# A change to a kernel

A Trainium2 kernel in raw Bass. Each change is traced through the code before it is run; then its result is given, and at the end why.

## The inputs

From the reference program:

~~~python
D_MODEL = 1024
BATCH = 1
SEQ = 256
DEPTH = 1
NORM_EPS = 1e-6
RWKV_HEAD = 64
RWKV_HEADS = D_MODEL // RWKV_HEAD
RWKV_DIM = RWKV_HEADS * RWKV_HEAD
DECAY_LORA = 64
ICLR_LORA = 64
GATE_LORA = 160
GN_EPS = 64e-5
RWKV_SPLIT = (RWKV_DIM, RWKV_DIM, RWKV_DIM, DECAY_LORA, ICLR_LORA, GATE_LORA)
RWKV_COLS = sum(RWKV_SPLIT)
NSA_HEAD = 64
NSA_HEADS = D_MODEL // NSA_HEAD
NSA_GROUPS = 4
NSA_HPG = NSA_HEADS // NSA_GROUPS
NSA_KV = NSA_GROUPS * NSA_HEAD
CMP_BLOCK = 32
CMP_STRIDE = 16
CMP_HIDDEN = 128
SLC_BLOCK = 64
N_SELECT = 16
WINDOW = 512
Q_BLOCK = 128
NSA_SPLIT = (NSA_HEADS * NSA_HEAD,) + (NSA_KV,) * 6 + (3 * NSA_HEADS,)
NSA_COLS = sum(NSA_SPLIT)
GATE_COLS = 2 * D_MODEL
IN_COLS = RWKV_COLS + NSA_COLS + GATE_COLS
D_FF = ((8 * D_MODEL // 3 + 255) // 256) * 256
CONV_W = 3
NEG_INF = -1e30
TINY = 1e-30
FORCE = 1e9
DEPTH_2 = 2
BLOCK = 128
EPS = 1e-6
HEAD_DIM = 64
SB_HEADS = 8
SW_HEADS = 8
SW_KV_HEADS = 2
SW_GROUP = SW_HEADS // SW_KV_HEADS
def setup_inputs(seed=0):
    out = dict(first_inputs(seed))
    for name, value in second_inputs(seed + 1).items():
        if name != "x":
            out[name + "_2"] = value
    return out
def setup_inputs(seed=0):
    import zlib
    import numpy as np
    out = dict(_drawn_inputs(seed))
    spreads = {}
    factors = {'rwkv_ln_b': 3.568,
     'cmp_pos_k': 8.0,
     'ffn_conv_b': 3.046,
     'attn_norm_2': 6.861,
     'ffn_norm_2': 4.414,
     'even_sinks_2': 8.0,
     'mla_q_norm_2': 8.0,
     'mla_kv_norm_2': 8.0,
     'final_norm_2': 2.842}
    for name, (base, spread) in spreads.items():
        noise = np.random.default_rng([zlib.crc32(name.encode()), seed]).standard_normal(out[name].shape)
        drawn = base * np.exp(spread * noise) if base else spread * noise
        out[name] = __import__('jax').numpy.asarray(drawn.astype(out[name].dtype))
    for name, factor in factors.items():
        out[name] = (out[name] * factor).astype(out[name].dtype)
    return out
~~~

## The kernel

This version passes the check below. Parts that the changes do not touch are left out, as marked.

~~~python
from contextlib import ExitStack
import math
import numpy as np
import concourse.bass as bass
from concourse import mybir
F32 = mybir.dt.float32
F32R = mybir.dt.float32r
I32 = mybir.dt.int32
ALU = mybir.AluOpType
ACT = mybir.ActivationFunctionType
AX = mybir.AxisListType.X
P = 128
S = 256
D = 1024
KT = D // P
NB = S // P
HD = 64
H = D // HD
PAIRS = H // 2
CH = 64
NC = S // CH
GROUPS = 4
HPG = H // GROUPS
N_CMP = (S - 32) // 16 + 1
SB_HEADS = 8
SW_HEADS = 8
Q_RANK, KV_RANK, ROPE = 384, 256, 32
F_FF = 2816
FT = F_FF // P
RING = 4
UNIT = 2048
# ... lines 32 to 34 left out
C_DECAY = math.exp(-0.5)
SCALE = HD ** -0.5
MLA_SCALE = (HD + ROPE) ** -0.5
KEYS = P + S
PLAN = [("lora", 1), ("rwkv", 16), ("nsa_q", 4), ("nsa_k", 4), ("nsa_v", 2), ("cmp", 2),
# ... lines 40 to 46 stand in the diff
for _name, _n in PLAN:
    U[_name] = N_UNITS
    N_UNITS += _n
CONST = [("ident", 128), ("headsum", 128), ("ones", 128), ("chunk", 256), ("tri", 128),
# ... lines 51 to 62 left out
N_SMALL = 0
# ... lines 64 to 71 left out
def build(nc, ins, out):
    weights, aux_d, const_d, small_d, rows_d, swbias_d, x_d, pos_d = ins
    with ExitStack() as ctx:
        def sb(name, shape, dt=F32):
            return ctx.enter_context(nc.sbuf_tensor(name, shape, dt))
        def sem(name):
            return ctx.enter_context(nc.semaphore(name))
        ps = [ctx.enter_context(nc.psum_tensor(f"ps{i}", [P, 512], F32)) for i in range(8)]
# ... lines 80 to 84 left out
        stat = sb("stat", [P, 20])
# ... lines 86 to 93 left out
            ring = region.enter_context(nc.sbuf_tensor("ring", [P, RING, UNIT], F32))
# ... lines 95 to 97 left out
            arena = region.enter_context(nc.sbuf_tensor("arena", [P, ARENA], F32))
        with ExitStack() as region:
# ... lines 100 to 104 left out
            region.enter_context(nc.sbuf_tensor("below_late", [P, LATE - 4 * UNIT], F32))
            late_r = region.enter_context(nc.sbuf_tensor("late_r", [P, 3, UNIT], F32R))
        sb("below_arena", [P, RING * UNIT + 3 * KT * S])
        w_hi, w_lo = sb("w_hi", [P, 2, UNIT], F32R), sb("w_lo", [P, 2, UNIT], F32R)
        h_hi, h_lo = sb("h_hi", [P, KT, S], F32R), sb("h_lo", [P, KT, S], F32R)
        a_hi, a_lo = sb("a_hi", [P, FT, S], F32R), sb("a_lo", [P, FT, S], F32R)
        top = [0]
        def carve(*shape):
            n = int(np.prod(shape))
            a = arena[:, top[0]:top[0] + n]
            top[0] += n
            assert top[0] <= ARENA, top[0]
            if len(shape) == 1:
                return a
            names = "abcd"[:len(shape)]
            pat = f"p ({' '.join(names)}) -> p {' '.join(names)}"
            return a.rearrange(pat, **{k: v for k, v in zip(names, shape)})
        def const(name):
            return cst[:, CO[name][0]:CO[name][1]]
        def small(name):
            return sml[:, SO[name][0]:SO[name][1]]
        ident = const("ident")
        headsum = const("headsum")
        ones = const("ones")
# ... lines 129 to 161 left out
        BK = carve(NC, 2, CH)
        AR = carve(NC, 2, CH)
        LR = [carve(2, NC, 2 * CH).rearrange("p h c (w t) -> p h c w t", w=2) for _ in range(2)]
        GR = [carve(NC, 2, CH) for _ in range(2)]
        SUV = [carve(NC, 2, CH) for _ in range(2)]
        BKT = [carve(NC, 2, CH) for _ in range(2)]
# ... lines 168 to 171 left out
        PQ = [carve(2, NC, CH) for _ in range(2)]
# ... lines 173 to 176 left out
        top[0] = first_top
# ... lines 178 to 194 left out
        top[0] = 4 * UNIT + 2 * (KT + FT) * S
# ... lines 196 to 198 left out
        top[0] = 4 * UNIT + 2 * KT * S
        qa, ka, qb = carve(8, S), carve(8, S), carve(8, S)
        kb = carve(2, S)
        va = carve(NB, 512)
        vb = carve(NB, P)
        swb = carve(8, S)
        beta = [carve(KEYS) for _ in range(2)]
        rest = [carve(KEYS) for _ in range(2)]
        left = [carve(KEYS + 2) for _ in range(2)]
# ... lines 208 to 216 stand in the diff
        unit_done = sem("unit_done")
        params_in = sem("params_in")
        x_in, ident_in, cst_in, first_sq, hT_ready, first_xn = map(sem, (
            "x_in", "ident_in", "cst_in", "first_sq", "hT_ready", "first_xn"))
        row_in = sem("row_in")
        phase = sem("phase")
        out_done = sem("out_done")
        phases = {}
        def phase_end(e):
            phases[id(e)] = phases.get(id(e), 0) + 1
            e.drain().then_inc(phase, 1)
            e.wait_ge(phase, 4 * phases[id(e)])
        def arrived(e, u, i=0, step=RING):
            assert step == RING
            e.wait_ge(slot_full[u % RING], 16 * (u // RING + 1) + 16 * i)
        norms = ["mix", "ffn0", "attn1", "ffn1", "attn2", "ffn2"]
        sq_ready = sem("sq_ready")
        root_ready = sem("root_ready")
        xn_ready = sem("xn_ready")
        tr_ready = sem("tr_ready")
        rows_mm, x_ready, row_sq, row_rstd, post_sq, post_rstd, xn_dve, xn_act, xT_mm, hi_out, lo_out = map(sem, (
# ... lines 238 to 240 left out
        lora_mm, lora_free, gates_tanh, lora_mix, lora_tanh, lora_ready, aux_in, eps_ready = map(sem, (
            "lora_mm", "lora_free", "gates_tanh", "lora_mix", "lora_tanh", "lora_ready", "aux_in", "eps_ready"))
        zrk_ready, zs_ready, mixed, kk2_ready, cum_ready, exp_ready, rk_ready, nrm_ready, bkar_ready = map(sem, (
# ... lines 244 to 263 left out
        b_staged, s_mm, max_ready, p_ready, t_mm, pt_ready, o_mm = map(sem, (
            "b_staged", "s_mm", "max_ready", "p_ready", "t_mm", "pt_ready", "o_mm"))
        gb_done, gb_ready, m_ready = map(sem, (
            "gb_done", "gb_ready", "m_ready"))
        ff_copied, ff_conv, ff_silu, ff_act = map(sem, (
            "ff_copied", "ff_conv", "ff_silu", "ff_act"))
        g_hi_ready, g_lo_ready, oa_ready, m_hi_ready, m_lo_ready = map(sem, (
            "g_hi_ready", "g_lo_ready", "oa_ready", "m_hi_ready", "m_lo_ready"))
        one_hi_p, one_hi_d, one_lo_d, one_lo_e = map(sem, (
            "one_hi_p", "one_hi_d", "one_lo_d", "one_lo_e"))
        w_hi_d, w_hi_p, w_lo_d, w_lo_p, h_hi_ready, act_split = map(sem, (
            "w_hi_d", "w_hi_p", "w_lo_d", "w_lo_p", "h_hi_ready", "act_split"))
        FU = FT + FT // 2
# ... lines 277 to 286 left out
            return ONE + 2 <= m < ONE + 10
        def pool_units(m):
            return sum(map(by_pool, range(m + 1)))
        def one_pair(m, k):
# ... lines 291 to 297 stand in the diff
        odd_first = (U["even_f"], U["mla_down"])
        def half_of(u0, m):
            return (m + (u0 in odd_first)) % 2
        def in_steps(e, step, tail=None):
# ... lines 302 to 306 left out
                        tail(j - 1, i)
            step(FT - 1, 0)
            if tail:
                tail(FT - 2, 0)
# ... lines 311 to 319 stand in the diff
        NSA0 = HEAD0
        a_scores, a_sig, a_max, a_exp, a_rec, a_w, a_p, a_t, a_pt, a_o, att_hi, att_lo = map(sem, (
            "a_scores", "a_sig", "a_max", "a_exp", "a_rec", "a_w", "a_p", "a_t", "a_pt", "a_o", "att_hi", "att_lo"))
        probs = [sc[:, 0, :], sc[:, 1, :], b_st[:, 0, :]]
        block = ctx.enter_context(nc.Block())
        @block.sync
        def _(sp):
# ... lines 327 to 329 left out
            for u in range(RING):
                sp.dma_start(ring[:, u, :], weights[u]).then_inc(slot_full[u], 16)
# ... lines 332 to 334 left out
            with sp.Fori(1, groups) as i:
                for j in range(RING):
                    sp.wait_ge(unit_done, i * RING + (j - RING + 1))
                    sp.dma_start(ring[:, j, :], weights[i * RING + j]).then_inc(slot_full[j], 16)
            for u in range(groups * RING, N_UNITS):
                sp.wait_ge(unit_done, u - RING + 1)
                sp.dma_start(ring[:, u % RING, :], weights[u]).then_inc(slot_full[u % RING], 16)
# ... lines 342 to 346 left out
        def _(pe):
# ... lines 348 to 437 left out
            def split_product(dst, pairs, first=True, last=True, before=None):
                for n, (l, r) in enumerate(pairs):
                    for a, b in ((0, 0), (0, 1), (1, 0)):
                        if before is not None and a == b:
                            before(n)
                        m = pe.matmul(dst, l[a], r[b], start=first and n == 0 and a == b,
                                      stop=last and n == len(pairs) - 1 and a == 1)
                return m
# ... lines 446 to 471 left out
            def unit_split(name, m):
                pe.wait_ge(w_lo_d, SPLIT[name] + m + 1)
                pe.wait_ge(w_lo_p, SPLIT[name] + m + 1)
            def split_f_unit(bank, name, m, before=None):
                unit_split(name, m)
                w = [t[:].rearrange("p s (k c) -> p s k c", k=KT) for t in (w_hi, w_lo)]
                for tile in range(2):
                    ins = split_product(bank[:, tile * S:(tile + 1) * S],
# ... lines 480 to 482 left out
                ins.then_inc(unit_done, 1)
            def out_rows(name, p0):
                w = [t[:].rearrange("p s (k c) -> p s k c", k=2) for t in (w_hi, w_lo)]
                for kt in range(KT):
                    for b in range(NB):
                        for hf in range(2):
                            if b == 0 and hf == 0:
                                pe.wait_ge(att_lo, p0 + kt + 1)
                                unit_split(name, kt // 2)
                            m = split_product(ps[4 + 2 * b + hf][:],
                                              [([t[:, kt, b * P:(b + 1) * P] for t in (h_hi, h_lo)],
                                                [t[:, kt // 2 % 2, kt % 2, hf * 512:(hf + 1) * 512] for t in w])],
                                              first=kt == 0, last=kt == KT - 1)
                            if kt == KT - 1:
                                m.then_inc(rows_mm, 1)
                            if kt % 2 and b and hf and kt < KT - 1:
# ... lines 499 to 511 stand in the diff
                        p_ready_of(s - 2)
                        if s >= 3:
                            pe.wait_ge(a_pt, t - 2)
                        for kt in range(3):
                            m = pe.transpose(ps[2][:, kt * P:(kt + 1) * P], probs[(s - 2) % 3][:, kt * P:(kt + 1) * P],
                                             ident)
                        m.then_inc(a_t, 1)
                    if s >= 6:
                        next(fill, None)
                    if s >= 3:
                        h = s - 3
                        pe.wait_ge(a_pt, t0 + h + 1)
                        if h % 2 == 0 and t0 + h >= 2:
                            pe.wait_ge(att_lo, (t0 + h) // 2)
                        o = ps[3][h % 2 * HD:(h % 2 + 1) * HD, 0:S]
                        pe.matmul(o, values(h, 0), pT[:, h % 2, 0:S], start=True, stop=False)
                        m = pe.matmul(o[:, P:S], values(h, 1), pT[:, h % 2, S:KEYS], start=False, stop=True)
                        if h % 2:
                            m.then_inc(a_o, 1)
                for _ in fill:
                    pass
# ... lines 533 to 934 left out
            def even_p(s):
                if s < SB_HEADS:
                    pe.wait_ge(a_w, s + 1)
                else:
                    pe.wait_ge(a_p, s - SB_HEADS + 1)
            def even_values(s, kt):
                if s < SB_HEADS:
                    return va[:, kt, s * HD:(s + 1) * HD]
                return vb[:, kt, (s - SB_HEADS) // 4 * HD:((s - SB_HEADS) // 4 + 1) * HD]
            heads_pipeline(0, even_scores, even_bank_free, even_p, even_values, out_rows("even_out", 0))
            normed(2)
            ffn_up(U["up1"], 1)
            ffn_down(1)
# ... lines 948 to 1006 stand in the diff
        @block.scalar
        def _(act):
            def high_half(m, first):
# ... lines 1010 to 1020 left out
            def take_mixer(n):
                act.wait_ge(unit_done, U["gate_b"] + n + 1)
                dst, f = (gbT, ACT.Tanh) if n < 4 else (mT, ACT.Copy)
                act.activation(dst[:, 2 * (n % 4):2 * (n % 4) + 2, :].rearrange("p a t -> p (a t)"), ps[6 + n % 2][:], f,
                               scale=0.5 if n < 4 else 1.0).then_inc(gb_done, 1)
# ... lines 1026 to 1035 left out
            def square_post(n_post):
                for q in range(4):
                    act.wait_ge(rows_mm, 4 * n_post + q + 1)
                    act.activation(xn[:, q // 2, (q % 2) * 512:(q % 2 + 1) * 512], ps[4 + q][:], ACT.Square,
                                   scale=1.0 / 32, accum_out=stat[:, 8 + q:9 + q]).then_inc(post_sq, 1)
            def square_x(r):
                for q in range(4):
                    act.wait_ge(x_ready, 4 * r + q + 1)
                    act.activation(xn[:, q // 2, (q % 2) * 512:(q % 2 + 1) * 512],
                                   x[:, q // 2, (q % 2) * 512:(q % 2 + 1) * 512], ACT.Square,
                                   scale=1.0 / 32, accum_out=stat[:, 12 + q:13 + q]).then_inc(row_sq, 1)
            def boundary(r, u_next, gain, n_post=None):
# ... lines 1048 to 1053 left out
                act.activation(xn[:, 1, 512:D], x[:, 1, 512:D], ACT.Copy,
                               scale=stat[:, 5:6]).then_inc(xn_act, 1)
# ... lines 1056 to 1068 left out
            def split_unit(u0, m, i=0):
                arrived(act, u0 + m, i)
                act.activation(w_hi[:, half_of(u0, m), WH:], ring[:, (u0 + m) % RING, WH:],
                               ACT.Copy).then_inc(w_hi_p, 1)
                act.activation(w_hi[:, half_of(u0, m), 0:WH], ring[:, (u0 + m) % RING, 0:WH],
                               ACT.Copy).then_inc(w_hi_d, 1)
# ... lines 1075 to 1083 left out
            def softmax_scale(t, j):
                act.wait_ge(a_rec, t + 1)
                act.activation(probs[j][:, 0:P], probs[j][:, 0:P], ACT.Copy, scale=am[:, j, 10:11])
                act.activation(probs[j][:, P:KEYS], probs[j][:, P:KEYS], ACT.Copy,
                               scale=am[:, j, 11:12]).then_inc(a_p, 1)
# ... lines 1089 to 1097 stand in the diff
                    split_unit(u0, m)
            def ffn_units(u0, body, tail=None):
                def step(j, i):
                    act.wait_ge(unit_done, u0 + 4 * i + j + 1)
                    split_unit(u0, j + 2, i)
# ... lines 1103 to 1107 left out
            def ffn_conv(u0):
# ... lines 1109 to 1111 left out
                def body(j, i):
                    act.wait_ge(ff_act, 4 + 4 * i + j - 1)
                    for a in range(2):
                        p = conv_p[:, 4 * i + j, 4 * a:4 * a + 4]
                        ins = act.activation(uc[j % 2][:, a, :], ps[j % 4][:, a * S:(a + 1) * S], ACT.Identity,
                                             scale=p[:, 2:3], bias=p[:, 3:4])
                    ins.then_inc(ff_copied, 1)
                ffn_units(u0, body, tail=silu)
            def ffn_silu(u0, n_ffn):
                def body(j, i):
                    act.wait_ge(ff_act, 4 + n_ffn * FT + 4 * i + j - 1)
# ... lines 1123 to 1133 left out
            for q in range(4):
                act.wait_ge(hT_ready, q + 1)
                for k in (2 * q, 2 * q + 1):
                    m = act.activation(g_hi[:, k, :], ps[4 + q][:, (k % 2) * S:(k % 2 + 1) * S], ACT.Copy,
                                       scale=small("g_mix")[:, k:k + 1])
# ... lines 1139 to 1314 left out
            for m in range(7):
                act.wait_ge(unit_done, U["even_f"] + m + 1)
                split_unit(U["even_f"], m + 2)
                src = ps[m % 2][0:HD, :].rearrange("p (a t) -> p a t", a=2)
                dst = (qa, qa, ka, ka, qb, qb, kb)[m]
                if m < 6:
                    act.activation(dst[0:HD, 4 * (m % 2):4 * (m % 2) + 4:2, :], src, ACT.Copy,
                                   scale=1.0 if m in (2, 3) else SCALE).then_inc(e_lo, 1)
                else:
                    act.activation(kb[0:HD, 0, :], src[:, 0, :], ACT.Copy).then_inc(e_lo, 1)
# ... lines 1325 to 1328 left out
            for s in range(H + 3):
                out_weights(U["even_out"], s)
                if s < SB_HEADS:
# ... lines 1332 to 1335 left out
                    act.activation(rest[s % 2], ps[s % 2][:, 0:KEYS], ACT.Sigmoid, scale=-1.0).then_inc(a_sig, 1)
# ... lines 1337 to 1342 left out
                    act.wait_ge(a_t, s - 1)
                    act.activation(pT[:, s % 2, :], ps[2][:, 0:KEYS], ACT.Copy).then_inc(a_pt, 1)
                if s >= 3 and s % 2 == 0:
                    out_high((s - 4) // 2)
# ... lines 1347 to 1384 stand in the diff
                    out_high(KT + (s - 4) // 2)
            boundary(4, U["up2"], small("g_ffn2")[:, KT:2 * KT])
            ffn_silu(U["up2"], 2)
            square_x(5)
        @block.vector
        def _(dve):
            def attention(N, n0, finish, sink=None, middle=None):
                for s in range(N + 2):
                    if s < N:
# ... lines 1394 to 1397 left out
                        else:
                            dve.wait_ge(b_staged, n0 + s // 2 + 1)
                            dve.sem_inc(apart, 1)
                            for a, b in ((0, P), (P, KEYS)):
                                dve.tensor_tensor_reduce(out=sc[:, j, a:b], in0=ps[j][:, a:b],
                                                         in1=b_st[:, s // 2 % 2, a:b],
                                                         scale=1.0, scalar=-3e38, op0=ALU.add, op1=ALU.max,
# ... lines 1405 to 1410 left out
                    if 1 <= s <= N:
# ... lines 1412 to 1414 left out
                        if middle is None:
                            dve.drain()
                            sums = mx[:, t % 2, 4:6]
                            if sink is not None:
                                dve.tensor_tensor(mx2[:, t % 2, 0:2], sums, mx[:, t % 2, 6:8], ALU.add)
                                dve.drain()
                                sums = mx2[:, t % 2, 0:2]
# ... lines 1422 to 1478 left out
            def first_half(u0, name, m, i=0):
                dve.wait_ge(w_hi_p, SPLIT[name] + 4 * i + m + 1)
                dve.tensor_tensor(w_lo[:, half_of(u0, m), WH:], ring[:, (u0 + m) % RING, WH:],
                                  w_hi[:, half_of(u0, m), WH:].bitcast(F32), ALU.subtract).then_inc(w_lo_p, 1)
            def second_half(u0, name, m, i=0):
                dve.wait_ge(w_hi_d, SPLIT[name] + 4 * i + m + 1)
                dve.tensor_tensor(w_lo[:, half_of(u0, m), 0:WH], ring[:, (u0 + m) % RING, 0:WH],
                                  w_hi[:, half_of(u0, m), 0:WH].bitcast(F32), ALU.subtract).then_inc(w_lo_d, 1)
            def split_unit(u0, name, m, i=0):
                first_half(u0, name, m, i)
                second_half(u0, name, m, i)
# ... lines 1490 to 1633 left out
            def masks(m):
# ... lines 1635 to 1642 left out
                for hh in range(2):
                    G = ps[4 + hh][:].rearrange("p (c w t) -> p c w t", c=NC, w=2)
# ... lines 1645 to 1918 left out
            rope = const("rope")
# ... lines 1920 to 1926 left out
            dve.tensor_copy(pos_n, rope_t)
            dve.drain()
            dve.tensor_copy(rope_t, pos_n)
            dve.drain()
            for part in TWO_PI:
                dve.scalar_tensor_tensor(ang, rope_t, -part, ang, ALU.mult, ALU.add)
                dve.drain()
            dve.tensor_scalar(rope_q[:, 0:1], rope[:, 1:2], 2 * math.pi, None, ALU.mult)
            dve.drain()
# ... lines 1936 to 1980 stand in the diff
                    out_low(KT + (s - 4) // 2)
            add_rows(4)
            boundary(4, U["up2"], "ffn2", small("g_ffn2")[:, KT:2 * KT])
            ffn_act(U["up2"], 2)
            add_rows(5)
            dve.wait_ge(row_in, 48)
            for b in range(NB):
                dve.wait_ge(row_rstd, 10 + b + 1)
                for hf in range(2):
                    cols = slice(hf * 512, (hf + 1) * 512)
# ... lines 1991 to 1993 left out
        def _(pool):
            def ffn_units(n_ffn):
                def split_act(j, i):
                    m = 4 * i + j
                    pool.wait_ge(ff_act, 4 + n_ffn * FT + m + 1)
                    pool.sem_inc(apart, 1)
                    pool.tensor_copy(a_hi[:, m, :], act_f[:, j % 2, :])
                    pool.drain()
                    pool.tensor_tensor(a_lo[:, m, :], act_f[:, j % 2, :], a_hi[:, m, :].bitcast(F32),
                                       ALU.subtract).then_inc(act_split, 1)
# ... lines 2004 to 2121 left out
            pool.dma_start(grow[:], rows_d[0:1, :].broadcast_to((P, D))).then_inc(row_in, 16)
# ... lines 2123 to 2128 left out
            pool.dma_start(grow[:], rows_d[1:2, :].broadcast_to((P, D))).then_inc(row_in, 16)
# ... lines 2130 to 2132 left out
            pool.dma_start(grow[:], rows_d[2:3, :].broadcast_to((P, D))).then_inc(row_in, 16)
            pool.dma_start(pos_i[:], pos_d.broadcast_to((P, S))).then_inc(rope_pos, 16)
            pool.dma_start(swb, swbias_d).then_inc(swb_in, 16)
            phase_end(pool)
            for m in range(4):
                split_whole(U["even_out"], "even_out", m)
            root_x(2)
# ... lines 2140 to 2148 stand in the diff
            ffn_units(2)
            root_x(5)
def _tiles(w, c0, c1):
    return w[:, c0:c1].reshape(w.shape[0] // P, P, c1 - c0).transpose(1, 0, 2)
def _constants():
# ... lines 2154 to 2180 left out
    rope = np.zeros((P, 3), np.float32)
    rope[HD:, 0] = np.tile(freq, 4)
# ... lines 2183 to 2192 left out
def _layout(v):
    cols = lambda a: a.reshape(-1, P).T
    w_in = v["w_in"][0]
    q0 = 3360
    kc, vc, ks, vs, kw, vw, gl, ga, gb = 4384, 4640, 4896, 5152, 5408, 5664, 5920, 5968, 6992
    units = []
    def fm(w, *ranges):
        units.append(np.concatenate([_tiles(w, a, b) for a, b in ranges], 2).reshape(P, UNIT))
# ... lines 2201 to 2238 left out
    half = ROPE // 2
    swap = np.concatenate([w[:, :r0], np.zeros((D, HD), np.float32), w[:, r0:],
                           w[:, r0 + half:], w[:, r0:r0 + half]], 1)
    for n in range(3):
# ... lines 2243 to 2254 stand in the diff
    assert weights.shape == (N_UNITS, P, UNIT), weights.shape
    aux = np.zeros((P, PAIRS, AUX), np.float32)
    heads = lambda a: a.reshape(-1, PAIRS, P)
    aux[0:64, :, 0:128] = heads(v["rwkv_w2"][0])
# ... lines 2259 to 2266 left out
    small = np.zeros((P, N_SMALL), np.float32)
# ... lines 2268 to 2285 left out
    table = v["rel_bias_table_2"][_bucket(rel)]
# ... lines 2287 to 2307 left out
~~~

## The check

Each version is built for the chip and then run in the instruction-level simulator with its race detector on. The run must end, and the outputs must be finite and agree with the reference within bounds. A version can fail by a data race, a semaphore race, a deadlock, NaN or inf, wrong values, a read of memory that it has not written, or a refusal by the build. The simulator fills memory that was never written with NaN and refuses most reads of bytes that still belong to an earlier tile.

## Change 1, to the kernel above

~~~diff
--- before.py
+++ after.py
@@ -40,7 +40,7 @@
         ("gate_b", 4), ("branch_a", 4), ("branch_b", 4), ("w_out", 4), ("up0", FT), ("down0", FT // 2),
         ("even_f", 6), ("even_kv", 1), ("even_v", 2), ("even_out", 4),
         ("up1", FT), ("down1", FT // 2),
-        ("mla_down", 3), ("mla_uq", 4), ("mla_uk", 1), ("mla_uv", 1), ("mla_out", 4),
+        ("mla_down", 3), ("mla_uq", 3), ("mla_uk", 1), ("mla_uv", 1), ("mla_uq3", 1), ("mla_out", 4),
         ("up2", FT), ("down2", FT // 2)]
 U = {}
 N_UNITS = 0
@@ -208,9 +208,10 @@
         top[0] = 4 * UNIT + 2 * KT * S
         qm, kmT = carve(H, S), carve(H, S)
         vm = carve(NB, D)
-        cq, ckv, kr = carve(3, S), carve(2, S), carve(S)
+        ckv, kr = carve(2, S), carve(S)
         csq = carve(5, S)
-        rstd_f = carve(2, S)
+        q_table = carve(S)
+        m_stat = carve(8)
         posf, ang, rope_t, rope_q, rt = carve(S), carve(S), carve(S), carve(S), carve(2, S)
         pos_n = carve(S).bitcast(I32)
         slot_full = [sem(f"slot_full{i}") for i in range(RING)]
@@ -291,7 +292,7 @@
             return [t.rearrange("p (k c) -> p k c", k=k) for t in (one_hi(m), one_lo(m))]
         SPLIT = {}
         n_split = 0
-        for name, n in (("ffn0", FU), ("even", 9), ("even_out", 4), ("ffn1", FU), ("mla", 3), ("mla_out", 4),
+        for name, n in (("ffn0", FU), ("even", 9), ("even_out", 4), ("ffn1", FU), ("mla", 9), ("mla_out", 4),
                         ("ffn2", FU)):
             SPLIT[name] = n_split
             n_split += n
@@ -311,9 +312,11 @@
                 tail(FT - 1, 0)
         WH = UNIT // 2
         e_lo, e_hi = map(sem, ("e_lo", "e_hi"))
-        m_ev, m_sq, m_sum, m_root, m_norm, rope_ready, q_lo, q_hi, kr_ready, k_lo, k_hi, rope_in = map(sem, (
-            "m_ev", "m_sq", "m_sum", "m_root", "m_norm", "rope_ready", "q_lo", "q_hi", "kr_ready", "k_lo", "k_hi",
-            "rope_in"))
+        m_mm, m_sums, m_root, m_norm, rope_ready, rope_in, rank_hi, rank_lo, qv_out, kv_out, kr_ready, kr_all = map(sem, (
+            "m_mm", "m_sums", "m_root", "m_norm", "rope_ready", "rope_in", "rank_hi", "rank_lo", "qv_out", "kv_out",
+            "kr_ready", "kr_all"))
+        MLA_MM = {name: n + 1 for n, name in enumerate((
+            "q0", "sums", "q2", "spread", "q4", "k0", "k1", "k2", "v00", "v01", "v10", "q6"))}
         apart = sem("apart")
         swb_in, rope_pos, final_ready = map(sem, ("swb_in", "rope_pos", "final_ready"))
         HEAD0 = 2
@@ -499,13 +502,15 @@
                                 m.then_inc(unit_done, 1)
                             yield
                 pe.drain().then_inc(unit_done, 1)
-            def heads_pipeline(t0, scores, bank_free, p_ready_of, values, fill):
+            def heads_pipeline(t0, scores, bank_free, p_ready_of, values, fill, early=iter(())):
                 for s in range(H + 3):
                     t = t0 + s
                     if s < H:
                         if s >= 2:
                             bank_free(s - 2)
                         scores(s, ps[s % 2]).then_inc(a_scores, 1)
+                    for _ in range(2):
+                        next(early, None)
                     if s >= 6:
                         next(fill, None)
                     if 2 <= s < H + 2:
@@ -948,59 +953,79 @@
             normed(3)
             for m in range(3):
                 split_f_unit(ps[m], "mla", m, input_ready(3) if m == 0 else None)
-            pe.wait_ge(m_sq, 1)
-            for k in range(3):
-                pe.matmul(ps[4][:, 0:S], ones, csq[:, k, :], start=k == 0, stop=k == 2)
-            for k in range(2):
-                m = pe.matmul(ps[4][:, S:2 * S], ones, csq[:, 3 + k, :], start=k == 0, stop=k == 1)
-            m.then_inc(m_sum, 1)
-            pe.wait_ge(m_norm, 1)
-            for h in range(H):
-                if h >= 2:
-                    pe.wait_ge(q_lo, h - 1)
-                    pe.wait_ge(q_hi, h - 1)
-                u = U["mla_uq"] + h // 4
-                arrived(pe, u)
-                w = ring[:, u % RING, 0:1536].rearrange("p (k c) -> p k c", k=3)
-                for k in range(3):
-                    m = pe.matmul(ps[6 + h % 2][:, 0:S], w[:, k, (h % 4) * P:(h % 4 + 1) * P], cq[:, k, :],
-                                  start=k == 0, stop=k == 2)
-                if h % 4 == 3:
-                    m.then_inc(unit_done, 1)
-                    pe.drain().then_inc(m_ev, 1)
-                else:
-                    m.then_inc(m_ev, 1)
-            u = U["mla_uk"]
-            arrived(pe, u)
-            w = ring[:, u % RING, :].rearrange("p (k c) -> p k c", k=2)
-            for t in range(8):
-                if t >= 2:
-                    pe.wait_ge(k_lo, t - 1)
-                    pe.wait_ge(k_hi, t - 1)
-                for k in range(2):
-                    m = pe.matmul(ps[t % 2][:, 0:S], w[:, k, t * P:(t + 1) * P], ckv[:, k, :], start=k == 0, stop=k == 1)
-                if t == 7:
-                    m.then_inc(unit_done, 1)
-                    pe.drain().then_inc(m_ev, 1)
-                else:
-                    m.then_inc(m_ev, 1)
-            u = U["mla_uv"]
-            arrived(pe, u)
-            w = ring[:, u % RING, :].rearrange("p (k c) -> p k c", k=2)
-            for b in range(NB):
-                for hf in range(2):
-                    for k in range(2):
-                        m = pe.matmul(ps[2 + 2 * b + hf][:], ckv[:, k, b * P:(b + 1) * P],
-                                      w[:, k, hf * 512:(hf + 1) * 512], start=k == 0, stop=k == 1)
-            m.then_inc(unit_done, 1)
-            phase_end(pe)
+            def mla_weights(m, keys, cols):
+                unit_split("mla", m)
+                return [t[:, (m + 1) % 2, 0:keys * cols].rearrange("p (k c) -> p k c", k=keys) for t in (w_hi, w_lo)]
+            def uq_pair(p, bank):
+                w = mla_weights(3 + p // 2 if p < 6 else 8, 3, 512)
+                for h in (2 * p, 2 * p + 1):
+                    mm = split_product(bank[:, (h % 2) * S:(h % 2 + 1) * S],
+                                       [([t[:, k, (h % 4) * P:(h % 4 + 1) * P] for t in w],
+                                         [t[:, k, :] for t in (a_hi, a_lo)]) for k in range(3)])
+                    if h % 2:
+                        mm.then_inc(unit_done if p % 2 else m_mm, 1)
+                    yield
+            def uv_half(hf, b, bank, signal):
+                w = mla_weights(7, 2, 1024)
+                split_product(bank[:], [([t[:, 3 + k, b * P:(b + 1) * P] for t in (a_hi, a_lo)],
+                                         [t[:, k, hf * 512:(hf + 1) * 512] for t in w])
+                                        for k in range(2)]).then_inc(signal, 1)
+            pe.wait_ge(rank_lo, 3)
+            for p, bank in enumerate((6, 7, 3, 0, 1, 2)):
+                if p == 2:
+                    pe.wait_ge(m_sums, 1)
+                    for grp, keys in ((0, range(3)), (1, range(3, 5))):
+                        for b in range(NB):
+                            for k in keys:
+                                mm = pe.matmul(ps[4][:, 4 * grp + 2 * b:4 * grp + 2 * b + 2],
+                                               csq[:, k, b * P:(b + 1) * P], ones[:, 0:2],
+                                               start=k == keys[0], stop=k == keys[-1])
+                    mm.then_inc(m_mm, 1)
+                if p == 4:
+                    pe.wait_ge(m_root, 1)
+                    for c in range(4):
+                        mm = pe.matmul(ps[5][:, c * P:(c + 1) * P], m_stat[:, 2 * c:2 * c + 1].broadcast_to((P, P)),
+                                       ident, start=True, stop=True)
+                    mm.then_inc(m_mm, 1)
+                if p == 5:
+                    pe.wait_ge(kr_ready, 1)
+                for _ in uq_pair(p, ps[bank]):
+                    pass
+            pe.wait_ge(rank_lo, 4)
+            w = mla_weights(6, 2, 1024)
+            for i in range(4):
+                if i >= 2:
+                    pe.wait_ge(qv_out, i - 1)
+                for t in (2 * i, 2 * i + 1):
+                    mm = split_product(ps[4 + i][:, (t % 2) * S:(t % 2 + 1) * S],
+                                       [([a[:, k, t * P:(t + 1) * P] for a in w],
+                                         [a[:, 3 + k, :] for a in (a_hi, a_lo)]) for k in range(2)])
+                mm.then_inc(m_mm if i < 3 else unit_done, 1)
+            pe.wait_ge(qv_out, 6)
+            uv_half(0, 0, ps[3], m_mm)
+            uv_half(0, 1, ps[2], m_mm)
+            def late_units():
+                pe.wait_ge(kv_out, 4)
+                uv_half(1, 0, ps[4], m_mm)
+                yield
+                uv_half(1, 1, ps[5], unit_done)
+                yield
+                yield from uq_pair(6, ps[6])
+                yield from uq_pair(7, ps[7])
             def mla_scores(h, bank):
-                q, k = qm[0:HD + ROPE, h, :], kmT[0:HD + ROPE, h, :]
+                pe.wait_ge(qv_out, 6 if h < 12 else h // 2 + 3)
+                pe.wait_ge(kv_out, 4)
+                pe.wait_ge(kr_all, 16)
+                q, k = qm[:, h, :], kmT[:, h, :]
                 pe.matmul(bank[:, 0:P], q[:, 0:P], k[:, 0:P], start=True, stop=True)
                 return pe.matmul(bank[:, P:KEYS], q[:, P:S], k, start=True, stop=True)
+            def mla_values(h, kt):
+                pe.wait_ge(kv_out, 5 + h // 8)
+                pe.wait_ge(qv_out, 7 + h // 8)
+                return vm[:, kt, h * HD:(h + 1) * HD]
             heads_pipeline(H, mla_scores, lambda h: pe.wait_ge(a_max, SW_HEADS + h + 1),
-                           lambda h: pe.wait_ge(a_p, SW_HEADS + h + 1),
-                           lambda h, kt: vm[:, kt, h * HD:(h + 1) * HD], out_rows("mla_out", KT))
+                           lambda h: pe.wait_ge(a_p, SW_HEADS + h + 1), mla_values, out_rows("mla_out", KT),
+                           late_units())
             normed(4)
             ffn_up(U["up2"], 2)
             ffn_down(2)
@@ -1089,9 +1114,11 @@
             def out_high(p):
                 act.wait_ge(a_o, p + 1)
                 act.activation(h_hi[:, p % KT, :], ps[3][:, 0:S], ACT.Copy).then_inc(att_hi, 1)
-            def out_weights(u0, s):
-                if s in (0, 1):
-                    split_unit(u0, s)
+            def out_weights(u0, s, s0=0):
+                if s in (s0, s0 + 1):
+                    if s == s0:
+                        act.wait_ge(unit_done, u0)
+                    split_unit(u0, s - s0)
                 if s in (9, 13):
                     m = (s - 1) // 4
                     act.wait_ge(unit_done, u0 + m - 1)
@@ -1347,38 +1374,61 @@
             boundary(2, U["up1"], small("g_ffn2")[:, 0:KT])
             ffn_silu(U["up1"], 1)
             boundary(3, U["mla_down"], small("g_attn2")[:, KT:2 * KT])
-            for m in range(3):
-                act.wait_ge(unit_done, U["mla_down"] + m + 1)
-                if m == 0:
-                    split_unit(U["mla_down"], 2)
-                for t in range(2):
-                    k = 2 * m + t
-                    if k == 5:
-                        continue
-                    dst = cq[:, k, :] if k < 3 else ckv[:, k - 3, :]
-                    act.activation(dst, ps[m][:, t * S:(t + 1) * S], ACT.Copy)
-                    e_ = act.activation(csq[:, k, :], ps[m][:, t * S:(t + 1) * S], ACT.Square)
-            e_.then_inc(m_sq, 1)
-            act.wait_ge(m_sum, 1)
-            act.activation(rstd_f[:, 0, :], ps[4][:, 0:S], ACT.Sqrt, bias=stat[:, 7:8], scale=1.0 / Q_RANK)
-            act.activation(rstd_f[:, 1, :], ps[4][:, S:2 * S], ACT.Sqrt, bias=stat[:, 7:8],
-                           scale=1.0 / KV_RANK).then_inc(m_root, 1)
+            def square_rank(k, m, t):
+                act.activation(csq[:, k, :], ps[m][:, t * S:(t + 1) * S], ACT.Square,
+                               scale=(Q_RANK if k < 3 else KV_RANK) ** -0.5)
+            down = U["mla_down"]
+            act.wait_ge(unit_done, down + 1)
+            split_unit(down, 2)
+            for k in range(2):
+                square_rank(k, 0, k)
+                ins = act.activation(a_hi[:, k, :], ps[0][:, k * S:(k + 1) * S], ACT.Copy,
+                                     scale=small("g_q")[:, k:k + 1])
+            ins.then_inc(rank_hi, 1)
             act.wait_ge(rope_in, 1)
             act.activation(rope_t, ang, ACT.Sin).then_inc(rope_ready, 1)
-            for h in range(H):
-                act.wait_ge(m_ev, h + 1)
-                act.activation(qm[0:HD, h, :], ps[6 + h % 2][0:HD, 0:S], ACT.Copy, scale=MLA_SCALE).then_inc(q_lo, 1)
-            for t in range(8):
-                act.wait_ge(m_ev, H + t + 1)
-                act.activation(kmT[0:HD, 2 * t, :], ps[t % 2][0:HD, 0:S], ACT.Copy).then_inc(k_lo, 1)
-            act.wait_ge(unit_done, U["mla_uv"] + 1)
-            for hf in range(2):
-                act.activation(vm[:, 0, hf * 512:(hf + 1) * 512], ps[2 + hf][:], ACT.Copy)
-            phase_end(act)
+            act.wait_ge(unit_done, down + 2)
+            square_rank(2, 1, 0)
+            act.activation(ckv[:, 0, :], ps[1][:, S:2 * S], ACT.Copy, scale=small("g_kv")[:, 0:1])
+            square_rank(3, 1, 1)
+            act.activation(a_hi[:, 2, :], ps[1][:, 0:S], ACT.Copy, scale=small("g_q")[:, 2:3]).then_inc(rank_hi, 1)
+            split_unit(down, 3)
+            act.wait_ge(unit_done, down + 3)
+            split_unit(down, 4)
+            act.activation(ckv[:, 1, :], ps[2][:, 0:S], ACT.Copy, scale=small("g_kv")[:, 1:2])
+            square_rank(4, 2, 0)
+            act.drain().then_inc(m_sums, 1)
+            act.wait_ge(m_mm, MLA_MM["sums"])
+            act.activation(m_stat, ps[4][:, 0:8], ACT.Copy).then_inc(m_sums, 1)
+            act.wait_ge(unit_done, down + 4)
+            split_unit(down, 5)
+            act.wait_ge(unit_done, down + 5)
+            split_unit(down, 6)
+            act.wait_ge(m_norm, 1)
+            act.activation(a_hi[:, 3:5, :].rearrange("p k t -> p (k t)"), ckv.rearrange("p k t -> p (k t)"),
+                           ACT.Copy).then_inc(rank_hi, 1)
+            act.wait_ge(unit_done, down + 6)
+            split_unit(down, 7)
+            for i in range(4):
+                if i < 3:
+                    act.wait_ge(m_mm, MLA_MM[f"k{i}"])
+                else:
+                    act.wait_ge(unit_done, U["mla_uk"] + 1)
+                for odd in range(2):
+                    ins = act.activation(kmT[0:HD, 4 * i + odd:4 * i + 4:2, :],
+                                         ps[4 + i][odd * HD:(odd + 1) * HD, :].rearrange("p (a t) -> p a t", a=2),
+                                         ACT.Copy)
+                ins.then_inc(kv_out, 1)
+            split_unit(down, 8)
+            act.wait_ge(m_mm, MLA_MM["v00"])
+            act.activation(vm[:, 0, 0:512], ps[3][:], ACT.Copy).then_inc(kv_out, 1)
             for s in range(H + 3):
-                out_weights(U["mla_out"], s)
+                out_weights(U["mla_out"], s, 3)
                 if s < H:
                     softmax_exp(SW_HEADS + s, s % 3)
+                if s == 1:
+                    act.wait_ge(m_mm, MLA_MM["v10"])
+                    act.activation(vm[:, 0, 512:D], ps[4][:], ACT.Copy).then_inc(kv_out, 1)
                 if 0 < s <= H:
                     softmax_scale(SW_HEADS + s - 1, (s - 1) % 3)
                 if s >= 3 and s % 2 == 0:
@@ -1936,45 +1986,73 @@
             dve.tensor_scalar(ang, ang, rope_q[:, 0:1], None, ALU.add)
             dve.drain()
             dve.tensor_scalar(ang, ang, 3.1415925, -3.1415925, ALU.min, ALU.max).then_inc(rope_in, 1)
-            split_unit(U["mla_down"], "mla", 2)
-            dve.wait_ge(m_root, 1)
-            dve.reciprocal(rstd_f, rstd_f)
-            dve.drain()
-            for k in range(3):
-                dve.scalar_tensor_tensor(cq[:, k, :], cq[:, k, :], small("g_q")[:, k:k + 1], rstd_f[:, 0, :],
-                                         ALU.mult, ALU.mult)
+            def low_rank_part(k, m, t):
+                dve.wait_ge(rank_hi, k // 2 + 1)
+                dve.scalar_tensor_tensor(a_lo[:, k, :], ps[m][:, t * S:(t + 1) * S], small("g_q")[:, k:k + 1],
+                                         a_hi[:, k, :].bitcast(F32), ALU.mult, ALU.subtract).then_inc(rank_lo, 1)
+            def take_queries(p, bank):
+                if p % 2:
+                    dve.wait_ge(unit_done, (U["mla_uq"] + p // 2 if p < 6 else U["mla_uq3"]) + 1)
+                else:
+                    dve.wait_ge(m_mm, MLA_MM[f"q{p}"])
+                dve.tensor_tensor(qm[:, 2 * p:2 * p + 2, :], ps[bank][:].rearrange("p (a t) -> p a t", a=2),
+                                  q_table.unsqueeze(1).broadcast_to((P, 2, S)), ALU.mult).then_inc(qv_out, 1)
+            down = U["mla_down"]
+            split_unit(down, "mla", 2)
             for k in range(2):
-                m = dve.scalar_tensor_tensor(ckv[:, k, :], ckv[:, k, :], small("g_kv")[:, k:k + 1], rstd_f[:, 1, :],
-                                             ALU.mult, ALU.mult)
-            m.then_inc(m_norm, 1)
+                low_rank_part(k, 0, k)
             dve.wait_ge(rope_ready, 1)
             dve.tensor_scalar(rope_t, rope_t, rope[:, 2:3], None, ALU.mult)
             dve.drain()
             dve.tensor_scalar(rope_q, rope_t, MLA_SCALE, None, ALU.mult)
             dve.drain()
-            def rotate(dst, src, table):
-                dve.tensor_tensor(rt[HD:HD + ROPE, 0, :], src[HD:HD + ROPE], table[HD:HD + ROPE], ALU.mult)
-                dve.tensor_tensor(rt[HD:HD + ROPE, 1, :], src[HD + ROPE:P], table[HD + ROPE:P], ALU.mult)
-                dve.drain()
-                return dve.tensor_tensor(dst, rt[HD:HD + ROPE, 0, :], rt[HD:HD + ROPE, 1, :], ALU.add)
-            rotate(kr[HD:HD + ROPE], ps[2][:, S:2 * S], rope_t).then_inc(kr_ready, 1)
-            for h in range(H):
-                dve.drain()
-                dve.wait_ge(m_ev, h + 1)
-                rotate(qm[HD:HD + ROPE, h, :], ps[6 + h % 2][:, 0:S], rope_q).then_inc(q_hi, 1)
-            for t in range(8):
-                dve.wait_ge(m_ev, H + t + 1)
-                dve.tensor_copy(kmT[0:HD, 2 * t + 1, :], ps[t % 2][HD:P, 0:S]).then_inc(k_hi, 1)
-            dve.wait_ge(unit_done, U["mla_uv"] + 1)
-            for hf in range(2):
-                dve.tensor_copy(vm[:, 1, hf * 512:(hf + 1) * 512], ps[4 + hf][:])
-            phase_end(dve)
+            dve.memset(rope_q[0:HD], MLA_SCALE)
+            low_rank_part(2, 1, 0)
+            split_unit(down, "mla", 3)
+            dve.wait_ge(unit_done, down + 3)
+            dve.wait_ge(m_sums, 1)
+            rotated = ps[2][:, S:2 * S]
+            for half_ in range(2):
+                dve.tensor_tensor(rt[HD:HD + ROPE, half_, :], rotated[HD + half_ * ROPE:HD + (half_ + 1) * ROPE],
+                                  rope_t[HD + half_ * ROPE:HD + (half_ + 1) * ROPE], ALU.mult)
+            dve.drain()
+            for half_ in range(2):
+                ins = dve.tensor_tensor(kr[HD + half_ * ROPE:HD + (half_ + 1) * ROPE], rt[HD:HD + ROPE, 0, :],
+                                        rt[HD:HD + ROPE, 1, :], ALU.add)
+            ins.then_inc(kr_ready, 1)
+            split_unit(down, "mla", 4)
+            split_unit(down, "mla", 5)
+            dve.wait_ge(m_mm, MLA_MM["spread"])
+            dve.tensor_tensor(ckv, ckv, ps[5][:, S:2 * S].unsqueeze(1).broadcast_to((P, 2, S)),
+                              ALU.mult).then_inc(m_norm, 1)
+            dve.tensor_tensor(q_table, rope_q, ps[5][:, 0:S], ALU.mult)
+            first_half(down, "mla", 6)
+            dve.wait_ge(rank_hi, 3)
+            dve.tensor_tensor(a_lo[:, 3:5, :], ckv, a_hi[:, 3:5, :].bitcast(F32), ALU.subtract).then_inc(rank_lo, 1)
+            second_half(down, "mla", 6)
+            dve.drain()
+            take_queries(0, 6)
+            take_queries(1, 7)
+            take_queries(2, 3)
+            first_half(down, "mla", 7)
+            take_queries(3, 0)
+            second_half(down, "mla", 7)
+            take_queries(4, 1)
+            take_queries(5, 2)
+            dve.wait_ge(m_mm, MLA_MM["v01"])
+            dve.tensor_copy(vm[:, 1, 0:512], ps[2][:]).then_inc(qv_out, 1)
+            split_unit(down, "mla", 8)
             for s in range(H + 3):
                 if s < H:
                     dve.wait_ge(a_scores, H + s + 1)
                     softmax_max(s % 3, ps[s % 2], const("causal")[:, 0:P], const("causal")[:, P:KEYS])
                 if 0 < s <= H:
                     softmax_sum(SW_HEADS + s - 1, (s - 1) % 3)
+                if s == 1:
+                    dve.wait_ge(unit_done, U["mla_uv"] + 1)
+                    dve.tensor_copy(vm[:, 1, 512:D], ps[5][:]).then_inc(qv_out, 1)
+                if s in (3, 4):
+                    take_queries(s + 3, s + 3)
                 if 2 <= s < H + 2:
                     take_pT(H + s - 2, s % 2)
                 if s >= 3 and s % 2 == 0:
@@ -2140,9 +2218,12 @@
             ffn_units(1)
             root_x(3)
             pool.wait_ge(kr_ready, 1)
-            for h in range(H):
-                pool.tensor_copy(kmT[HD:HD + ROPE, h, :], kr[HD:HD + ROPE])
-            phase_end(pool)
+            pool.dma_start(kmT[HD:P], kr[HD:P].unsqueeze(1).broadcast_to((HD, H, S))).then_inc(kr_all, 16)
+            pool.wait_ge(m_sums, 2)
+            pool.sem_inc(apart, 1)
+            pool.tensor_scalar(m_stat, m_stat, 1e-6, None, ALU.add)
+            pool.drain()
+            pool.tensor_tensor(m_stat, m_stat, stat[:, 16:17].broadcast_to((P, 8)), ALU.pow).then_inc(m_root, 1)
             for m in range(4):
                 split_whole(U["mla_out"], "mla_out", m)
             root_x(4)
@@ -2243,12 +2324,13 @@
         fm(swap, (n * 256, (n + 1) * 256))
     w = v["mla_w_uq_2"][0].reshape(Q_RANK, H, HD + ROPE)
     w = np.concatenate([w, w[:, :, HD + half:], w[:, :, HD:HD + half]], 2).reshape(Q_RANK, H * P)
-    for n in range(4):
-        t = _tiles(w, n * 512, (n + 1) * 512).reshape(P, -1)
-        units.append(np.concatenate([t, np.zeros((P, UNIT - t.shape[1]), np.float32)], 1))
+    uq = [_tiles(w, n * 512, (n + 1) * 512).reshape(P, -1) for n in range(4)]
+    uq = [np.concatenate([t, np.zeros((P, UNIT - t.shape[1]), np.float32)], 1) for t in uq]
     w = v["mla_w_ukv_2"][0].reshape(KV_RANK, H, 2 * HD)
+    units.extend(uq[:3])
     units.append(_tiles(w[:, :, :HD].reshape(KV_RANK, D), 0, D).reshape(P, UNIT))
     units.append(_tiles(w[:, :, HD:].reshape(KV_RANK, D), 0, D).reshape(P, UNIT))
+    units.append(uq[3])
     tm(v["mla_w_o_2"][0], 0, D, 2)
     ffn(up[1], F_FF, v["ffn_w_down_2"][1])
     weights = np.stack(units)
~~~

### Trace

1. Hunks in order.
- PLAN: `mla_uq` goes from 4 units to 3, and `mla_uq3` is added after `mla_uv`. The total is unchanged.
- Carves: at `top[0] = 4 * UNIT + 2 * KT * S`, `cq` and `rstd_f` go; `q_table` and `m_stat` come.
- SPLIT: "mla" grows from 3 to 9.
- Semaphores: a new set, plus the `MLA_MM` numbering.
- `heads_pipeline`: gains `early`.
- PE MLA block: rewritten. It reads `a_hi`, `a_lo`, `w_hi`, `w_lo`, `csq`, `m_stat`; all eight banks are used; `phase_end(pe)` is gone.
- ACT `out_weights`: gains `s0`. ACT MLA: writes `a_hi[:, 0:5]`, `csq`, `ckv`, `m_stat`, `kmT`, `vm`.
- DVE MLA: writes `a_lo[:, 0:5]`, `q_table`, `qm`, `kr`, `vm`.
- Pool: a DMA into `kmT[HD:P]`, and the power on `m_stat`.
- `_layout`: the order of units.

2. Units and PLAN. `_layout` emits uq[0..2], the K unit, the V unit, uq[3]; PLAN gives uq 3, uk, uv, uq3. With `mla_down` = d the units are d+3..d+5, d+6, d+7, d+8, so split index m equals unit minus d. `mla_weights` takes half `(m + 1) % 2`, and `half_of` gives the same because `mla_down` is in `odd_first`. For m = 6 both give half 1. These agree.

3. Do the `m_mm` values match their names? PE issues, in order: p=0 (q0, 1); sums 2; p=2 q2 3; spread 4; p=4 q4 5; k0, k1, k2 6 to 8; `uv_half(0,0)` 9; `(0,1)` 10; `(1,0)` 11; p=6 12. `MLA_MM` lists the same. Odd p, the fourth K step and `uv_half(1,1)` raise `unit_done`: d+4, d+5, d+6, d+7, d+8, d+9. The list matches.

4. Is there a cycle? PE p=4 waits `m_root` 1, which needs Pool after `m_sums` 2. ACT raises that after `m_mm` 2, before p=2's products. DVE waits for "spread" after splits 4 and 5. Split 5 on ACT waits `unit_done` d+4, which p=1 gives. Split 6 waits d+5, from p=3. `rank_lo` 4 needs `rank_hi` 3, which needs `m_norm` from DVE after the spread. PE's K steps i=2 and 3 wait `qv_out` 1 and 2, which need only earlier products. `mla_scores(0)` needs `qv_out` 6, `kv_out` 4 and `kr_all` 16, all raised without it. No cycle appears.

5. PSUM banks. ps[0]: ACT reads, raises `rank_hi` 1, then DVE reads; PE rewrites at p=3 after `rank_lo` 3. ps[1]: ACT's last read carries `rank_hi` 2, then DVE reads for `rank_lo` 3. ps[2]: ACT drains before `m_sums` 1, DVE waits that, and PE waits `kr_ready` before p=5. The four sum groups in ps[4] run one after another; the Trainium skill's PSUM page says a starting matmul clears written-bits of the bank and not data, so finished sums survive.

6. Values of the norm. `csq` holds x²/rank, the sums are per token, and Pool adds 1e-6 and raises to `stat[:, 16:17]`. The writer of that column is in left-out lines. The spread uses `m_stat[:, 2c]` repeated along columns against `ident`, giving rstd[n] in every row. Both operands are fp32. The arithmetic closes.

7. Now the new use of `a_hi` and `a_lo`: where do these bytes lie? They were FFN buffers only. After the region that holds `arena` has closed, `sb("below_arena", [P, RING * UNIT + 3 * KT * S])` skips what stood beneath the arena, and `w_hi`, `w_lo`, `h_hi`, `h_lo`, `a_hi`, `a_lo` follow. They lie over the arena. In elements from its start:
- - `w_hi`, `w_lo`: 2·2048 each, 0 to 8192.
- `h_hi`, `h_lo`: 8·256 each, 8192 to 12288.
- `a_hi`: 22·256 = 5632, 12288 to 17920.
- `a_lo`: 17920 to 23552.

The code's own markers agree: one carve restarts at `4 * UNIT + 2 * (KT + FT) * S` = 23552, past `a_lo`. The sizes of lines 95 to 97 are not shown, but this marker corroborates the base.

8. Where do the MLA carves lie? They start at `4 * UNIT + 2 * KT * S` = 12288, past `h_lo` only.
- `qm`: 16·256, 12288 to 16384.
- `kmT`: 16384 to 20480.
- `vm`: 20480 to 22528.
- `ckv`: 22528 to 23040; `kr` to 23296; `csq` to 24576.

So `a_hi[:, 0:5]`, 12288 to 13568, is `qm` heads 0 to 4. `a_lo[:, 0:5]`, 17920 to 19200, is `kmT` heads 6 to 10. The old MLA never touched `a_hi` or `a_lo`, so the overlay was harmless there. Does the new code order the two uses?

9. `a_lo` against the DMA. Pool: `pool.wait_ge(kr_ready, 1)`, then `pool.dma_start(kmT[HD:P], ...)` over all 16 heads. This writes partitions 64 to 127 of offsets 16384 to 20480, and `a_lo[64:128, 0:5]` is inside. `kr_ready` comes from DVE after `m_sums` 1. PE meanwhile runs `uq_pair(0)` onward after `rank_lo` 3, reading `a_lo[:, 0:3]` over all 128 partitions. No wait of Pool covers PE's products: neither `m_mm` nor `unit_done` stands between. PE waits `kr_ready` only at p=5, and `kr_all` only in `mla_scores`. The DMA write and PE's reads at p=0 to 5 are unordered. DVE's later write of `a_lo[:, 3:5]` (heads 9 and 10) is unordered with the DMA too.

10. `a_hi` against `qm`. DVE, after "spread", runs `take_queries(0, 6)`, writing `qm[:, 0:2, :]`, which is `a_hi[:, 0:2]`. It waits `m_mm` 1, and its earlier wait was `m_mm` 4. PE's p=4 and p=5, issued after the spread, still read `a_hi[:, 0:3]` through `split_product`. Nothing holds DVE until p=5 ends. `take_queries(1, 7)` writes heads 2 and 3, which are `a_hi` tiles 2 and 3; the K products read tile 3 later. `uq_pair(6)` and `(7)` read `a_hi` tiles 0 to 2 after heads 0 to 3 have certainly replaced them.

11. Could a removed barrier have closed this? The `phase_end` calls of PE, ACT, DVE and Pool go together, so their counts stay equal, but no barrier replaces them between the products and the `qm` or `kmT` writes. Such a barrier would not rescue the late `uq3` products in any case.

12. Weighing. The DMA of step 9 and the DVE writes of step 10 overlap PE operands with no ordering on any schedule, so the race detector should meet this before outputs are compared. Clobbered ranks would also give wrong values, a later consequence. Counts, banks and unit order closed. The forecast is a data race in SBUF, first between the `kmT` DMA and PE's reads of `a_lo`, or DVE's `qm` write and `a_hi`.

Verdict before the run: it fails with a data race (chance of passing: 6 in 100).

### Result

The version failed with a data race.

~~~text
RaceCondition: Single-core race (core 0)
WRITE(arena) without proper synchronization with prior op READ(a_lo) which is PE instruction #7362, but this WRITE is only synchronized with PE instructions through #7333. The current op is SDMA packets on SWDGE queue 0 (qPoolDynamic) engines 0,1,2,3,4,5,6,7,8,9,10,11,12,13,14,15 (#6 on engine 0).
Prior Instruction I-7264 :  PE Matmult out=[dt.float32@ps7_set+256:[[512, 128], [1, 256]]] in=[dt.float32r@a_lo_set:[[5632, 128], [1, 256]], dt.float32r@w_hi_set+384:[[4096, 128], [1, 128]]] start_tensor_calc=False stop_tensor_calc=False tile_size=(128, 128) tile_position=(0, 0) 
Current Instruction I-13951 :  PL DMACopy wait:S[kr_ready]>=1 out=[dt.float32@arena_set+1829888:[[28336, 64], [256, 16], [1, 256]]] in=[dt.float32@arena_set+1836544:[[28336, 64], [0, 16], [1, 256]]] queue=qPoolDynamic mode=Copy oob_is_err=True cce_op=AluOpType.bypass single_packet=False ant_dge_precooked=False  update:S[kr_all]+=16
~~~

## Trying a fix

Step 9 found this race. The Pool DMA waiting `kr_ready` writes `kmT` at 1829888 - 64·28336 = 16384; PE #7362 reads an `a_lo` tile there, while synchronization reaches only #7333. Step 10's `qm` overlap is the same slip. The carves must leave both rank slices free.

~~~diff
--- before.py
+++ after.py
@@ -207,8 +207,12 @@
         left = [carve(KEYS + 2) for _ in range(2)]
         top[0] = 4 * UNIT + 2 * KT * S
-        qm, kmT = carve(H, S), carve(H, S)
+        top[0] += 5 * S
+        qm, kr = carve(H, S), carve(S)
+        top[0] += 5 * S
+        kmT = carve(H, S)
+        csq = carve(5, S)
+        top[0] -= 5 * S
         vm = carve(NB, D)
-        ckv, kr = carve(2, S), carve(S)
-        csq = carve(5, S)
+        ckv = carve(2, S)
         q_table = carve(S)
         m_stat = carve(8)
~~~

`qm` and `kr` fill 13568 to 17920, between the rank slices; `kmT` starts at 19200, past `a_lo[:, 0:5]`. `csq` shares bytes with `vm`, whose first write follows the sums through `m_mm`. The last carve ends at 27912, under the row of 28336. The new risks are that sharing, the rope carves' move over bytes with left-out users, and a hidden second fault in the many rewritten waits; the printed waits close, so passing is likely. Chance of passing: 82 in 100.

The patched version passed the check.

The pass confirms that moving the carves ends the reported race and uncovers no second fault in the simulator; the patched version was not run on a chip. It cures the fault: no wait is added, and no part of the change or overlap is given up. The cause's "reads an `a_lo` tile there" is wrong: 16384 is where `kmT` starts, and the tile read starts at 17920, inside `kmT`. Neither skip was tested alone.

## Why change 1 failed

The deciding rule comes from the code's layout and the message: names that share bytes need a wait between one engine's last read of the same bytes through one and another engine's first write of them through the other. Before the change PE read `cq` and `ckv`, carved apart. A chip would be harmed (not run): PE reaches `uq_pair(6)` after `kr_all`, when `a_lo` tiles 0 to 2 already hold `kr` on partitions 64 to 127. The Trainium skill's page "Trainium Architecture — The Big Picture" says that the engines synchronize only through semaphores.

The trace in hindsight. The forecast was right. Step 9 decided it, naming the pair that the message reports; steps 7 and 8 supplied the offsets, and the message's source offset gives 23040 for `kr`, as step 8 has it. The arena base in step 7 rested partly on left-out lines, and "They were FFN buffers only" on unseen ones; the reported overlap and the pass of the patched version support the base, though the message prints no address of `a_lo`, and nothing shown settles that phrase. Step 6 left the writer of `stat[:, 16:17]` open, and the later pass of the same lines supports it. The second fault, `qm` over `a_hi[:, 0:5]` in step 10, was never reported by a run; it is not in the patched version, where `qm` starts at 13568, where those tiles end.

To carry over. When a change reuses a buffer from another phase as an operand, compute its byte range against every carve live in the new phase. For each overlap, find the wait, or the chain of waits, that orders its last use before the overlay's first write.
